# A change to a kernel

A Trainium2 kernel in raw Bass. Each change is traced through the code before it is run; then its result is given, and at the end why.

## The inputs

From the reference program:

~~~python
D_MODEL = 1024
BATCH = 1
SEQ = 128
DEPTH = 1
DEC_BATCH = 1
DEC_SEQ = 512
PAST_LEN = 128
GRID_W = 64
SSD_EXPAND = 2
SSD_D_INNER = SSD_EXPAND * D_MODEL
SSD_HEADDIM = 64
SSD_HEADS = SSD_D_INNER // SSD_HEADDIM
SSD_GROUPS = 8
D_STATE = 128
CONV_W = 5
CHUNK = 128
XBC_DIM = SSD_D_INNER + 2 * SSD_GROUPS * D_STATE
N_HEADS = 16
N_KV_HEADS = 4
HEAD_DIM = D_MODEL // N_HEADS
Q_BLOCK = 128
ROPE_THETA = 10000.0
N_KEYS = 128
N_EXPERTS = N_KEYS * N_KEYS
PEER_HEADS = 8
PEER_TOPK = 16
PEER_DQ = 256
TOK_BLOCK = 128
EPS = 1e-6
IN_SIZES = (SSD_D_INNER, XBC_DIM, SSD_HEADS, SSD_HEADS, N_HEADS * HEAD_DIM,
            N_KV_HEADS * HEAD_DIM, N_KV_HEADS * HEAD_DIM, D_MODEL, D_MODEL)
IN_DIM = SSD_D_INNER + XBC_DIM + 2 * SSD_HEADS + N_HEADS * HEAD_DIM + 2 * N_KV_HEADS * HEAD_DIM + 2 * D_MODEL
kernel_name = "hybrid_ssd_gqa_peer_diffusion_step"
~~~

The reference program's inputs, by name, type and shape:

~~~text
x_prompt: float32 [1, 128, 1024]
x_sample: float32 [1, 512, 1024]
cache_k: float32 [1, 1, 128, 4, 64]
cache_v: float32 [1, 1, 128, 4, 64]
state_ssm_fwd: float32 [1, 1, 32, 64, 128]
state_ssm_bwd: float32 [1, 1, 32, 64, 128]
c: float32 [1, 1024]
c_ctx: float32 [1024]
w_ada: float32 [1, 1024, 6144]
b_ada: float32 [1, 6144]
norm1_w: float32 [1, 1024]
norm2_w: float32 [1, 1024]
w_in: float32 [1, 1024, 9792]
conv_w: float32 [1, 5, 4096]
conv_b: float32 [1, 4096]
a_log_f: float32 [1, 32]
a_log_b: float32 [1, 32]
dt_bias_f: float32 [1, 32]
dt_bias_b: float32 [1, 32]
d_skip: float32 [1, 32]
ssd_norm_w: float32 [1, 2048]
w_ssd_out: float32 [1, 2048, 1024]
q_norm_w: float32 [1, 64]
k_norm_w: float32 [1, 64]
w_attn_out: float32 [1, 1024, 1024]
w_o: float32 [1, 1024, 1024]
w_pq: float32 [1, 1024, 2048]
peer_keys: float32 [1, 8, 2, 128, 128]
peer_u: float32 [1, 16384, 1024]
peer_v: float32 [1, 16384, 1024]
final_norm_w: float32 [1024]
~~~

## The kernel

This version passes the check below. Parts that the changes do not touch are left out, as marked.

~~~python
from contextlib import ExitStack
import concourse.bass as bass
from concourse import mybir
F32 = mybir.dt.float32
F32R = mybir.dt.float32r
U32 = mybir.dt.uint32
BF16 = mybir.dt.bfloat16
ALU = mybir.AluOpType
ACT = mybir.ActivationFunctionType
AX = mybir.AxisListType
P = 128
D = 1024
KD = D // P
T = 640
NT = T // P
TH = T // 2
EPS = 1e-6
UC = 256
# ... lines 19 to 21 left out
NH, NKV, HD = 16, 4, 64
# ... lines 23 to 34 left out
N_TOK = 6
# ... lines 36 to 47 left out
U_TOK = 0
U_SSD = U_TOK + N_TOK
# ... lines 50 to 60 left out
class Stream:
    def __init__(self, nc, K):
        self.nc, self.K = nc, K
    def load(self, sp, n, slot):
        K = self.K
# ... lines 66 to 69 left out
    def hi(self, act, n, slot, tensor_through=True):
        K = self.K
        act.wait_ge(K.w_loaded[slot], (n - slot + 2) * 8)
        if tensor_through:
            act.wait_ge(K.hilo_free, n + 1)
        self.nc.scalar.activation(K.whi[slot][:, :], K.raw[slot][:, :], ACT.Copy).then_inc(K.w_hi_done, 1)
    def lo(self, dve, n, slot):
        K = self.K
        dve.wait_ge(K.w_hi_done, n + 1)
        self.nc.vector.tensor_tensor(K.wlo[slot][:, :], K.raw[slot][:, :], K.whi[slot][:, :].bitcast(F32),
                                     ALU.subtract).then_inc(K.w_lo_done, 1)
    def ready(self, pe, n):
        pe.wait_ge(self.K.w_lo_done, n + 1)
def mm3(nc, out, lhs, rhs, first, last):
    (lh, ll), (rh, rl) = lhs, rhs
    nc.tensor.matmul(out, lh, rh, start=first, stop=False)
    nc.tensor.matmul(out, lh, rl, start=False, stop=False)
    return nc.tensor.matmul(out, ll, rh, start=False, stop=last)
def phase_modulate(nc, K, ctx):
    S = Stream(nc, K)
    sem = K.phase_semaphores(ctx)
    sb = lambda n, s, d=F32: ctx.enter_context(nc.sbuf_tensor(n, s, d))
    qt, kt = K.QT[:, :, :].rearrange("p k t -> p (k t)"), K.KT[:, :, :].rearrange("p k t -> p (k t)")
    ada = ([K.raw[0], K.raw[1], qt[:, 0:8 * UC], qt[:, 8 * UC:16 * UC], kt[:, 0:8 * UC]]
# ... lines 94 to 100 stand in the diff
    rstd = sb("rstd", [P, NT])
    b_col = sb("b_col", [P, 48])
# ... lines 103 to 112 stand in the diff
    sq_done = sem("m_sq"); ms_done = sem("m_ms"); rt_done = sem("m_rt"); rstd_done = sem("m_rstd")
    xn_done = sem("m_xn"); xT_done = sem("m_xT"); xT_ev = sem("m_xT_ev"); dt_mm = sem("m_dt_mm"); dt_ev = sem("m_dt_ev"); hf_done = sem("m_hf"); hhi_done = sem("m_hhi"); hlo_done = sem("m_hlo")
    dtw_in = sem("m_dtw_in"); dtw_hi = sem("m_dtw_hi"); dtw_lo = sem("m_dtw_lo")
    row_done = sem("m_row_done"); col_done = sem("m_col"); modc_done = sem("m_modc"); scale_done = sem("m_scale")
    block = K.block
    @block.sync
    def _(sp):
        K.enter(sp)
        sp.dma_start(cT[:, :, :], K.c_cols).then_inc(c_in, 16)
        sp.dma_start(xt[:, :, :], K.x.rearrange("(t p) d -> p t d", p=P)).then_inc(x_in, 16)
        for u in range(8):
            sp.dma_start(ada[u][:, :], K.w_ada[u]).then_inc(ada_in[u], 16)
        sp.dma_start(dtw[:, :], K.w_dt).then_inc(dtw_in, 16)
        sp.wait_ge(ada_used, 1)
# ... lines 127 to 131 left out
    def _(pool):
        K.enter(pool)
        nc.gpsimd.memset(K.ident[:, :], 0.0).then_inc(zeroed, 1)
        nc.gpsimd.memset(K.ones[:, :], 1.0).then_inc(zeroed, 1)
# ... lines 136 to 138 left out
        nc.gpsimd.affine_select(out=K.tri_le[:, :], in_=K.ones[:, :], compare_op=ALU.is_ge, fill=0.0, base=0,
                                pattern=[[1, P]], channel_multiplier=-1).then_inc(iota_done, 1)
        nc.gpsimd.affine_select(out=K.tri_gt[:, :], in_=K.ones[:, :], compare_op=ALU.is_gt, fill=0.0, base=0,
                                pattern=[[-1, P]], channel_multiplier=1).then_inc(iota_done, 1)
        nc.gpsimd.affine_select(out=K.tri_ge[:, :], in_=K.ones[:, :], compare_op=ALU.is_ge, fill=0.0, base=0,
                                pattern=[[-1, P]], channel_multiplier=1).then_inc(iota_done, 1)
        nc.gpsimd.affine_select(out=K.tri_lt[:, :], in_=K.ones[:, :], compare_op=ALU.is_gt, fill=0.0, base=0,
                                pattern=[[1, P]], channel_multiplier=-1).then_inc(iota_done, 1)
        nc.gpsimd.iota(K.iota[:, :], pattern=[[1, P]], base=0, channel_multiplier=0,
                       allow_small_or_imprecise_dtypes=True).then_inc(iota_done, 1)
        K.leave(pool)
    @block.scalar
    def _(act):
# ... lines 152 to 157 left out
        for t in range(NT):
            if t:
                act.wait_ge(sq_done, t)
            nc.scalar.activation(sq, xt[:, t, :], ACT.Square, accum_out=ssq[:, t:t + 1]).then_inc(sq_done, 1)
        act.wait_ge(ms_done, 1)
        nc.scalar.activation(rstd[:, :], ssq[:, :], ACT.Sqrt).then_inc(rt_done, 1)
        for t in range(NT):
            for h in range(2):
                act.wait_ge(xT_done, 2 * t + h + 1)
                nc.scalar.activation(xT[:, 4 * h:4 * h + 4, t * P:(t + 1) * P], ps_x[t % 3][h][:, :, :], ACT.Copy).then_inc(xT_ev, 1)
# ... lines 168 to 185 stand in the diff
        K.enter(dve)
        def split(kd):
            dve.wait_ge(hf_done, 2 * kd + 2)
            nc.vector.tensor_copy(K.hT[0][:, kd, :], xT[:, kd, :]).then_inc(hhi_done, 1)
            dve.wait_ge(hhi_done, kd + 1)
            nc.vector.tensor_tensor(K.hT[1][:, kd, :], xT[:, kd, :], K.hT[0][:, kd, :].bitcast(F32), ALU.subtract).then_inc(hlo_done, 1)
        nc.vector.memset(ps_row[:, :], 0.0).then_inc(row_zero, 1)
        dve.wait_ge(sq_done, NT)
        nc.vector.tensor_scalar(ssq[:, :], ssq[:, :], 1.0 / D, EPS, ALU.mult, ALU.add).then_inc(ms_done, 1)
# ... lines 195 to 197 left out
        for t in range(NT):
            nc.vector.tensor_scalar(xt[:, t, :], xt[:, t, :], rstd[:, t:t + 1], None, ALU.mult).then_inc(xn_done, 1)
        dve.wait_ge(small, 32)
        dve.wait_ge(col_done, 1)
        for b in range(2):
            nc.vector.tensor_tensor(modc[:, 8 * b:8 * b + 8, :].rearrange("p (j h) c -> p j h c", h=2),
                                    ps_col[:, 2 * b:2 * b + 2, :].rearrange("p h (j x) -> p j h x", j=4)[:, :, :, 0:2],
                                    b_col[:, 8 * b:8 * b + 8].rearrange("p (j h) -> p j h", h=2).unsqueeze(3).to_broadcast([P, 4, 2, 2]),
                                    ALU.add).then_inc(modc_done, 1)
        dve.wait_ge(modc_done, 2)
        nc.vector.tensor_copy(K.add1[:, :, :], modc[:, 0:8, :]).then_inc(scale_done, 1)
        nc.vector.tensor_scalar(K.mul1[:, :, :], modc[:, 8:16, :], 1.0, None, ALU.add).then_inc(scale_done, 1)
        dve.wait_ge(scale_done, 2)
# ... lines 211 to 222 stand in the diff
        pe.sem_inc(K.hilo_free, 2)
        def transposes(t):
            pe.wait_ge(xn_done, t + 1)
            for h in range(2):
                if t >= 3:
                    pe.wait_ge(xT_ev, 2 * (t - 3) + h + 1)
                for k in range(4):
                    kd = 4 * h + k
                    mm = nc.tensor.transpose(ps_x[t % 3][h][:, k, :], xt[:, t, kd * P:(kd + 1) * P], K.ident[:, :])
                mm.then_inc(xT_done, 1)
# ... lines 233 to 236 left out
        pe.wait_ge(row_zero, 1)
        for b in range(2):
            for j in range(4):
                pe.wait_ge(ada_in[4 * b + j], 16)
            for k in range(KD):
                for j in range(4):
                    mm = nc.tensor.matmul(ps_row[32 * j:32 * j + 2, b * UC:(b + 1) * UC], K.silu_c[:, k, :],
                                          ada[4 * b + j][:, k * UC:(k + 1) * UC], start=(k == 0), stop=(k == KD - 1))
            pe.drain().then_inc(ada_used, 1)
        pe.wait_ge(row_done, 1)
# ... lines 247 to 262 stand in the diff
    sem = K.phase_semaphores(ctx)
    sb = lambda n, s, d=F32: ctx.enter_context(nc.sbuf_tensor(n, s, d))
# ... lines 265 to 275 stand in the diff
    xdt = sb("xdt", [P, NT, 64]); ax = sb("ax", [P, NT, 64]); ex = sb("ex", [P, NT, 64])
# ... lines 277 to 288 left out
    ada_in = [sem(f"t_ada_in{j}") for j in range(4)]; ada_used = sem("t_ada_used")
    row_zero = sem("t_row_zero"); row_ev = sem("t_row_ev"); grow_done = sem("t_grow")
    mm_done = sem("t_mm"); sq_done = sem("t_sq"); ms_done = sem("t_ms"); rt_done = sem("t_rt"); x_read = sem("t_x_read")
    v_done = sem("t_v"); src_done = sem("t_src"); ck_done = sem("t_ck"); k0_done = sem("t_k0"); tr_done = sem("t_tr"); tr_ev = sem("t_tr_ev")
    modc_done = sem("t_modc"); scale_done = sem("t_scale")
    dt_mm = sem("t_dt_mm"); chain = sem("t_chain"); ex_done = sem("t_ex"); ax_done = sem("t_ax")
    na_done = sem("t_na"); dtA_done = sem("t_dtA"); cum_mm = sem("t_cum_mm"); cum_exp = sem("t_cum_exp")
    k_out = sem("t_k_out"); v_out = sem("t_v_out"); g_out = sem("t_g_out")
    bc = lambda ap: ap.partition_broadcast(P).rearrange("p o h -> p (o h)")
# ... lines 298 to 304 stand in the diff
            n = NT * (2 * i + 1) + AT[t]
            if n < NT * N_TOK:
                follows.setdefault((n // NT, n % NT), []).append(chunk(i, t))
            else:
                tail.append(chunk(i, t))
    ORDER = [g for u in range(N_TOK) for t in range(NT) for g in follows.get((u, t), [])] + tail
    turn = {g: n for n, g in enumerate(ORDER)}
    block = K.block
    @block.sync
    def _(sp):
        K.enter(sp)
# ... lines 316 to 323 stand in the diff
        sp.dma_start(nega[:, 32:64], bc(K.a_log_b)).then_inc(par_in, 16)
        sp.dma_start(wq[:, :], bc(K.q_norm_w)).then_inc(nrm_in, 16)
# ... lines 326 to 332 stand in the diff
        sp.wait_ge(brow_zero, 1)
        for j in range(4):
            for i, part in enumerate((2, 5)):
                sp.dma_start(b_row[32 * j:32 * j + 2, i * UC:(i + 1) * UC],
                             K.b_ada[:, part * D + j * UC:part * D + (j + 1) * UC].partition_broadcast(2).rearrange("a o d -> a (o d)")).then_inc(brow_in, 16)
        S.load(sp, 3, 1)
        ada_load(1)
# ... lines 340 to 348 left out
        sp.wait_ge(v_done, 1)
        sp.dma_start(K.out_new_v, K.vals[:, 0, :]).then_inc(v_out, 16)
        sp.wait_ge(grow_done, 1)
        for j in range(4):
            for i in range(2):
                sp.dma_start(K.gates[0:2, i * D + j * UC:i * D + (j + 1) * UC], b_row[32 * j:32 * j + 2, i * UC:(i + 1) * UC]).then_inc(g_out, 16)
# ... lines 355 to 358 left out
        K.leave(sp)
# ... lines 360 to 365 stand in the diff
            for f in range(2):
# ... lines 367 to 373 left out
    def _(act):
        K.enter(act)
        def square(i, t):
            act.wait_ge(mm_done, NT * i + t + 1)
            n = (QH if i < 2 else KH) * HD
            nc.scalar.activation(sq[t % 2][:, 0:n], ps[t][:, 0:n], ACT.Square).then_inc(sq_done, 1)
            if i == 2:
                nc.scalar.activation(K.vals[:, t, :], ps[t][:, n:2 * UC], ACT.Copy).then_inc(v_done, 1)
# ... lines 382 to 386 left out
        def evacuate(g):
# ... lines 388 to 391 left out
            else:
                i, t = (g - 1) // NT, (g - 1) % NT
                cols = slice(t * P, (t + 1) * P)
                out = K.QT[:, 4 * i:4 * i + 4, cols] if i < 2 else K.KT[:, :, cols]
            nc.scalar.activation(out, ps_t[n % 2][:, :, :], ACT.Copy).then_inc(tr_ev, 1)
        act.wait_ge(par_in, 64)
# ... lines 398 to 409 stand in the diff
            if i == 0:
# ... lines 411 to 414 left out
            square(i, 3)
# ... lines 416 to 428 stand in the diff
            for t in range(2, NT):
                evacuate(chunk(i, t))
            if i < PAIRS - 1:
                S.hi(act, 2 * i + 4, 0)
        K.leave(act)
    @block.vector
    def _(dve):
# ... lines 436 to 442 left out
        def normed(i, t):
# ... lines 444 to 452 left out
            if i == 2:
                dve.wait_ge(v_done, t + 1)
            nc.vector.tensor_tensor(heads(x), heads(ps[t][:, 0:n * HD]), s.unsqueeze(2).to_broadcast([P, n, HD]),
                                    ALU.mult).then_inc(x_read, 1)
            dve.wait_ge(x_read, c + 1)
            if turn[g] >= 3 and g >= 4:
                dve.wait_ge(tr_done, turn[g - 3] + 1)
            kd = o[:, :].rearrange("p (h c d) -> p h c d", h=KH, c=2)
            if t == 0:
# ... lines 462 to 464 left out
                else:
# ... lines 466 to 468 left out
                    nc.vector.tensor_copy(kd[:, :, 1, :], heads(kn0[:, :])).then_inc(src_done, 1)
# ... lines 470 to 475 left out
            qo = (o[:, :] if i < 2 else kd[:, :, 0, :]).rearrange("p (h a f d) -> p h a f d" if i < 2 else "p h (a f d) -> p h a f d", a=2, f=2, d=16)
            for f, (j, op) in enumerate(((0, ALU.subtract), (1, ALU.add))):
                link(nc.vector.tensor_tensor(t1[:, 0:n], a, tab(0, j), ALU.mult))
                link(nc.vector.tensor_tensor(t2[:, 0:n], b, tab(1, 1 - j), ALU.mult))
                last = nc.vector.tensor_tensor(qo[:, :, :, f, :], t1[:, 0:n], t2[:, 0:n], op)
                if f == 0 or i == 2:
                    link(last)
                else:
# ... lines 484 to 489 stand in the diff
        dve.wait_ge(par_in, 64)
        dve.wait_ge(dt_mm, 1)
# ... lines 492 to 498 stand in the diff
        link(nc.vector.tensor_tensor(sr[:, :, :], ex[:, :, :], pl[:, :, :], ALU.mult))
# ... lines 500 to 505 left out
        dve.wait_ge(na_done, 1)
# ... lines 507 to 522 stand in the diff
                dve.wait_ge(tr_done, turn[COLS] + 1)
                for b in range(2):
                    nc.vector.tensor_tensor(modc[:, 8 * b:8 * b + 8, :].rearrange("p (j h) c -> p j h c", h=2),
                                            ps_t[turn[COLS] % 2][:, 2 * b:2 * b + 2, :].rearrange("p h (j x) -> p j h x", j=4)[:, :, :, 0:2],
                                            b_col[:, 24 + 8 * b:32 + 8 * b].rearrange("p (j h) -> p j h", h=2).unsqueeze(3).to_broadcast([P, 4, 2, 2]),
                                            ALU.add).then_inc(modc_done, 1)
                dve.wait_ge(modc_done, 2)
# ... lines 530 to 537 left out
        dve.wait_ge(ada_used, 4)
        nc.vector.tensor_tensor(b_row[:, :], ps_row[:, :], b_row[:, :], ALU.add).then_inc(grow_done, 1)
        K.leave(dve)
    @block.tensor
    def _(pe):
        K.enter(pe)
        def rows(b):
            for j in range(4):
                pe.wait_ge(ada_in[j], 16 * (b + 1))
            for kd in range(KD):
                for j in range(4):
                    nc.tensor.matmul(ps_row[32 * j:32 * j + 2, b % 2 * UC:(b % 2 + 1) * UC], K.silu_c[:, kd, :],
                                     ada[j][:, kd * UC:(kd + 1) * UC], start=(kd == 0), stop=(kd == KD - 1))
            pe.drain().then_inc(ada_used, 1)
        def transposes(g):
# ... lines 553 to 561 left out
            for j in range(4):
                if g == 0:
                    src = ckd[:, j, :, :].rearrange("p c d -> p (c d)")
                else:
# ... lines 566 to 576 stand in the diff
                for kd in range(KD):
                    mm = mm3(nc, ps[t][:, s * UC:(s + 1) * UC], (K.hT[0][:, kd, tc], K.hT[1][:, kd, tc]),
                             (wh[:, kd, :], wl[:, kd, :]), kd == 0, kd == KD - 1)
                if s == 1:
                    mm.then_inc(mm_done, 1)
                if t == NT - 1:
# ... lines 583 to 601 stand in the diff
        unit(3)
        pe.wait_ge(row_ev, 1)
        rows(2)
        unit(4)
# ... lines 606 to 611 stand in the diff
    S = Stream(nc, K)
    sem = K.phase_semaphores(ctx)
    sb = lambda n, s, d=F32: ctx.enter_context(nc.sbuf_tensor(n, s, d))
    SCALE = float(HD) ** -0.5
    STEPS = [(hp, qt) for hp in range(NH // 2) for qt in range(1, NT)]
    PARTS = [(hp, half) for hp in range(NH // 2) for half in range(2)]
    BEGIN = {4 * hp + 2 * half: i for i, (hp, half) in enumerate(PARTS)}
    END = {4 * hp + 2 * half + 1: i for i, (hp, half) in enumerate(PARTS)}
    J = len(STEPS)
# ... lines 621 to 626 left out
    part_of = lambda j: 2 * STEPS[j][0] + (STEPS[j][1] > 2)
    first = lambda j: STEPS[j][1] == 1
# ... lines 629 to 634 stand in the diff
    sc_done = sem("a_sc"); mx_done = sem("a_mx"); nb_done = sem("a_nb"); exp_done = sem("a_exp"); rc_done = sem("a_rc")
    pn_done = sem("a_pn"); pT_done = sem("a_pT"); ptev = sem("a_ptev"); pv_done = sem("a_pv"); oev = sem("a_oev")
# ... lines 637 to 643 stand in the diff
        sp.wait_ge(silu_done, g + 1)
        sp.dma_start(K.xc_dram[g], xc[g % 2][:, :, :].rearrange("p m t -> p (m t)")).then_inc(xc_out[g % 2], 16)
# ... lines 646 to 660 left out
    def _(pool):
        K.enter(pool)
        nc.gpsimd.memset(cin[:, :, :], 0.0).then_inc(zero, 1)
        K.clear_previous(pool)
# ... lines 665 to 671 stand in the diff
                pe.wait_ge(exp_done, 2 * j)
            def score(e, at, n, q_tile, key):
                rows = slice(64 * e, 64 * e + 64)
                return nc.tensor.matmul(ps_s[:, e, at:at + n], K.QT[rows, hp, q_tile * P:(q_tile + 1) * P],
                                        K.KT[rows, hp // 2, key:key + n], start=True, stop=True)
            for e in range(2):
                score(e, 0, 512, qt, P)
            if first(j):
# ... lines 680 to 695 left out
        def pv(i):
            hp, half = PARTS[i]
            kv = slice((hp // 2) * HD, (hp // 2 + 1) * HD)
            rows = [slice(64 * e, 64 * e + 64) for e in range(2)]
# ... lines 700 to 708 left out
        def piece(p):
            m, half = p // 2, p % 2
            u = m // 2
            if p % 4 == 0:
                S.ready(pe, U_SSD + u)
            if half == 0 and m:
                pe.wait_ge(cin_done, m)
            wh, wl = (x[u % 2][:, :].rearrange("p (k c) -> p k c", k=KD) for x in (K.whi, K.wlo))
            ah, al = K.hT
            cols = slice((m % 2) * P, (m % 2 + 1) * P)
            for k in range(4 * half, 4 * half + 4):
                for lhs, rhs, f, l in ((wh, ah, k == 0, False), (wh, al, False, False), (wl, ah, False, k == KD - 1)):
                    for h in range(2):
# ... lines 722 to 737 stand in the diff
        K.leave(pe)
    @block.vector
    def _(dve):
# ... lines 741 to 780 left out
        for j in range(J + 2):
            if j - 2 in END and j < J + 1:
                output(END[j - 2])
            if j < J:
                maxima(j)
            if 1 <= j < J:
                for w in range(TAPS[0]):
                    convolve(j - 1, w)
# ... lines 789 to 794 stand in the diff
                for w in range(TAPS[0], CW):
# ... lines 796 to 799 left out
        K.last_output = lambda dve: output(len(PARTS) - 1)
        K.last_convolution = last_convolution
        K.leave(dve)
    @block.scalar
    def _(act):
# ... lines 805 to 816 left out
        def evacuate(j, e):
# ... lines 818 to 826 left out
            nc.scalar.activation(PT[i % 2][:, e, 4, at:at + P], last_turn, ACT.Copy).then_inc(ptev, 1)
# ... lines 828 to 852 left out
        K.last_silu = lambda act: silu(GROUPS - 1)
        K.leave(act)
    K.last_store, K.xc_out = (lambda sp: store_xc(sp, GROUPS - 1)), xc_out
    K.all_sums, K.outputs_copied = pv_done, oev
def phase_attn_out(nc, K, ctx):
    S = Stream(nc, K)
    sem = K.phase_semaphores(ctx)
    sb = lambda n, s, d=F32: ctx.enter_context(nc.sbuf_tensor(n, s, d))
    oT = [sb(f"g_oT{i}", [P, KD, T], F32R) for i in range(2)]
    yb = [sb(f"g_yb{i}", [P, 4, TH]) for i in range(2)]
    ps = [[ctx.enter_context(nc.psum_tensor(f"g_ps{s}{i}", [P, TH], F32)) for i in range(4)] for s in range(2)]
# ... lines 864 to 884 left out
    def _(pe):
        K.enter(pe)
        for i in range(N_AT):
# ... lines 888 to 891 left out
            wh, wl = (x[s][:, :].rearrange("p (k c) -> p k c", k=KD) for x in (K.whi, K.wlo))
# ... lines 893 to 937 left out
    K.yb_evicted, K.yb_out = ev_done, out_done
def phase_ssd(nc, K, ctx):
    S = Stream(nc, K)
    sem = K.phase_semaphores(ctx)
    sb = lambda n, s, d=F32: ctx.enter_context(nc.sbuf_tensor(n, s, d))
    pb = lambda n, s: ctx.enter_context(nc.psum_tensor(n, s, F32))
    XW = HPG * HP
    STEPS = GROUPS * NT
# ... lines 946 to 983 left out
    PIECES = [(u, i) for u in range(N_ZG) for i in range(NT if u % 2 == 0 else 4)]
    def pieces_by(q):
        last = len(PIECES) - 4
# ... lines 987 to 1118 left out
    def _(pe):
# ... lines 1120 to 1169 left out
        def piece(u, i):
            s = u % 2
            if i == 0:
                S.ready(pe, U_ZG + u)
            wh, wl = (x[s][:, :].rearrange("p (k c) -> p k c", k=KD) for x in (K.whi, K.wlo))
            if s == 0:
                n, tc = u // 2 * NT + i, slice(i * P, (i + 1) * P)
                if n:
                    pe.wait_ge(z_copied, n)
                for k in range(KD):
                    mm = mm3(nc, ps_z[:, :], (K.hT[0][:, k, tc], K.hT[1][:, k, tc]), (wh[:, k, :], wl[:, k, :]),
                             k == 0, k == KD - 1)
                mm.then_inc(z_mm, 1)
            else:
                m, half = i // 2, i % 2
                n = u // 2 * 2 + m
                if half == 0 and n:
                    pe.wait_ge(g_copied, n)
                cols = slice(m * P, (m + 1) * P)
                for k in range(4 * half, 4 * half + 4):
                    for lhs, rhs, first, last in ((wh, K.hT[0], k == 0, False), (wh, K.hT[1], False, False),
                                                  (wl, K.hT[0], False, k == KD - 1)):
                        for h in range(2):
                            mm = nc.tensor.matmul(ps_g[:, h, 0:TH], lhs[:, k, cols], rhs[:, k, h * TH:(h + 1) * TH],
                                                  start=first, stop=last)
                if half:
                    mm.then_inc(g_mm, 1)
# ... lines 1197 to 1370 left out
def phase_ssd_out(nc, K, ctx):
    S = Stream(nc, K)
    sem = K.phase_semaphores(ctx)
    sb = lambda n, s, d=F32: ctx.enter_context(nc.sbuf_tensor(n, s, d))
# ... lines 1375 to 1378 left out
    K.merged_hi_last = sb("o_mhl", [P, 2, T], F32R)
# ... lines 1380 to 1385 left out
    K.merged_hi = sb("o_mh", [P, 6, T], F32R)
    ps = [[ctx.enter_context(nc.psum_tensor(f"o_ps{s}{i}", [P, 512], F32)) for i in range(4)] for s in range(2)]
# ... lines 1388 to 1405 left out
    def _(sp):
        K.enter(sp)
        def rows(g):
            if g >= 3:
                sp.wait_ge(tr_done, 4 * (g - 2))
            sp.dma_start(y[g % 3][:, :, :], K.y_dram[:, g * GW:(g + 1) * GW].rearrange("(t p) c -> p t c", p=P)).then_inc(y_in[g % 3], 16)
# ... lines 1412 to 1585 left out
    K.all_products, K.merged_split = mm_done, ml
def phase_mix_out(nc, K, ctx):
    S = Stream(nc, K)
    sem = K.phase_semaphores(ctx)
    sb = lambda n, s, d=F32: ctx.enter_context(nc.sbuf_tensor(n, s, d))
# ... lines 1591 to 1600 left out
    ps = [ctx.enter_context(nc.psum_tensor(f"x_ps{t}", [P, 2 * UC], F32)) for t in range(NT)]
    ps_x = [ctx.enter_context(nc.psum_tensor(f"x_px{i}", [P, 4, P], F32)) for i in range(3)]
# ... lines 1603 to 1628 left out
    def _(pe):
# ... lines 1630 to 1639 left out
        for n in range(U_O, U_PQ):
            i, s = (n - U_O) // 2, n % 2
            S.ready(pe, n)
            wh, wl = (w[s][:, :].rearrange("p (k c) -> p k c", k=KD) for w in (K.whi, K.wlo))
# ... lines 1644 to 1667 left out
    def _(act):
# ... lines 1669 to 1677 left out
        def modulated(t):
            for h in range(2):
                n = half(t, h)
                act.wait_ge(tr_done, n + 1)
                for k in range(4):
                    kd = 4 * h + k
# ... lines 1684 to 1743 left out
def phase_route(nc, K, ctx):
    S = Stream(nc, K)
    sem = K.phase_semaphores(ctx)
    sb = lambda n, s, d=F32: ctx.enter_context(nc.sbuf_tensor(n, s, d))
# ... lines 1748 to 1764 left out
    ps_S = ctx.enter_context(nc.psum_tensor("r_psS", [P, 2, TS], F32))
    ps_D = [ctx.enter_context(nc.psum_tensor(f"r_psD{m}", [P, TD], F32)) for m in range(2)]
    ps = [ps_S[:, 0, :], ps_D[0][:, :], ps_S[:, 1, :], ps_D[1][:, :]]
    ps_k = [ctx.enter_context(nc.psum_tensor(f"r_pk{i}", [P, 2, 2, NKEYS], F32)) for i in range(3)]
    ps_u = [ctx.enter_context(nc.psum_tensor(f"r_pu{m}", [P, TD], F32)) for m in range(2)]
    ps_t = ps_u[1][:, :].rearrange("p (r c) -> p r c", r=3)
# ... lines 1771 to 1794 left out
    def _(pool):
        K.enter(pool)
        for h in range(LOOKED_UP):
# ... lines 1798 to 1805 left out
            pair = found.rearrange("p (c t) n -> p c t n", c=2)
# ... lines 1807 to 1812 left out
    def _(pe):
        K.enter(pe)
        def queries(h, s):
# ... lines 1816 to 1818 left out
            wh, wl = (w[s][:, :].rearrange("p (k c) -> p k c", k=KD) for w in (K.whi, K.wlo))
# ... lines 1820 to 1922 left out
    def _(dve):
# ... lines 1924 to 1972 left out
        def look_up(h):
# ... lines 1974 to 1980 left out
            pair = found.rearrange("p (c t) n -> p c t n", c=2)
# ... lines 1982 to 2002 left out
def phase_gates(nc, K, ctx):
    sem = K.phase_semaphores(ctx)
    sb = lambda n, s, d=F32: ctx.enter_context(nc.sbuf_tensor(n, s, d))
    TB, Q, HOT = 64, 8, 3
    STEPS, BLOCKS = TB // Q, TD // TB
# ... lines 2008 to 2014 left out
    ps = [[ctx.enter_context(nc.psum_tensor(f"e_ps{u}{i}", [P, Q // 2, P], F32)) for i in range(2)] for u in range(2)]
    ps_iota = ctx.enter_context(nc.psum_tensor("e_iota", [P, P], F32))
    iota_done = sem("e_iota_done"); id_done = sem("e_id"); row_mm = sem("e_row_mm"); row_done = sem("e_row")
    hot_done = sem("e_hot"); weighted = sem("e_weighted"); mm_done = sem("e_mm"); ev_done = sem("e_ev")
    out = K.g_out
    K.ae_in = sem("p_ae_in"); K.ve_in = [sem("p_ve_in0"), sem("p_ve_in1")]
    K.gate_products, K.gates_copied, K.rows_copied, K.last_gates = mm_done, ev_done, row_done, stage[(BLOCKS - 1) % 2]
    block = K.block
    @block.sync
    def _(sp):
# ... lines 2025 to 2031 left out
        for b in range(G_PAIRED):
            sp.wait_ge(ev_done, 2 * STEPS * (b + 1))
            rows = K.g_pairs[:, :, b].rearrange("n j i t -> j n (i t)")
# ... lines 2035 to 2060 left out
    def _(pe):
        K.enter(pe)
        def rows(t):
            if t:
                pe.wait_ge(row_done, 2 * t)
            for k in range(KD):
                o = ps_h[k // 4][:, k % 4, :]
                nc.tensor.matmul(o, K.h2S[0][:, k, t * P:(t + 1) * P], identr[:, :], start=True, stop=False)
                mm = nc.tensor.matmul(o, K.h2S[1][:, k, t * P:(t + 1) * P], identr[:, :], start=False, stop=True)
            mm.then_inc(row_mm, 1)
# ... lines 2071 to 2102 left out
def phase_experts(nc, K, ctx):
    sem = K.phase_semaphores(ctx)
    sb = lambda n, s, d=F32: ctx.enter_context(nc.sbuf_tensor(n, s, d))
    TB = 64
    CYCLE, LEAD = 6, 4
    PART = (0, 3, 6, 8, 10, 12)
    R = N_PLAIN
    early_of = lambda r: ((r - LEAD) // CYCLE, (r - LEAD) % CYCLE) if LEAD <= r < R - LEAD else None
    COUNT = [4 if early_of(r) is None else (5, 5, 5, 4, 5, 4)[early_of(r)[1]] for r in range(R)]
# ... lines 2112 to 2228 left out
    def _(pe):
        K.enter(pe)
        def hidden(r):
            slot = slot_of(u_unit(r))
            pe.wait_ge(K.w_lo_done, u_unit(r) + 1)
            wh, wl = (x[slot][:, :].rearrange("p (k c) -> p k c", k=KD) for x in (K.whi, K.wlo))
# ... lines 2235 to 2243 left out
        def output(r):
# ... lines 2245 to 2247 left out
            first, last = r == 0, r == R - 1
# ... lines 2249 to 2328 left out
    def _(dve):
# ... lines 2330 to 2338 left out
        def gated(n, a):
            dve.wait_ge(g_in[n % 2], 32 * (n // 2 + 1))
            for c in range(2):
                rows = a[:, c, :].rearrange("p (b t) -> p b t", t=TB)
# ... lines 2343 to 2374 left out
        for r in range(R):
            first = COUNT[r] - 2
# ... lines 2377 to 2447 left out
def run_phase(nc, K, phase, begins=True, ends=True):
    if begins:
        K.new_ctx, K.new_sems, K.phases_left = ExitStack(), [], K.phases_run
        K.phases_run += 1
    phases_left, sem_ctx, sems = K.phases_left, K.new_ctx, K.new_sems
    def phase_semaphores(ctx):
        def sem(name):
            sems.append(sem_ctx.enter_context(nc.semaphore(name)))
            return sems[-1]
        return sem
    def clear_previous(pool):
        if begins:
            for s in K.previous_sems:
                pool.sem_clear(s)
    def enter(engine):
        if begins and phases_left:
            engine.wait_ge(K.left, 5 * phases_left)
    def leave(engine):
        if ends:
            engine.drain().then_inc(K.left, 1)
    K.phase_semaphores, K.clear_previous, K.enter, K.leave = phase_semaphores, clear_previous, enter, leave
    with ExitStack() as ctx:
        phase(nc, K, ctx)
    if ends:
        K.previous_ctx.close()
        K.previous_ctx, K.previous_sems = K.new_ctx, K.new_sems
def build(nc, K):
    ctx = ExitStack()
    with ctx:
        sb = lambda n, s, d=F32: ctx.enter_context(nc.sbuf_tensor(n, s, d))
        sem = lambda n: ctx.enter_context(nc.semaphore(n))
        K.raw = [sb(f"w_raw{i}", [P, 8 * UC]) for i in range(2)]
        K.whi = [sb(f"w_hi{i}", [P, 8 * UC], F32R) for i in range(2)]
        K.wlo = [sb(f"w_lo{i}", [P, 8 * UC], F32R) for i in range(2)]
        K.w_loaded = [sem("w_loaded0"), sem("w_loaded1")]
        K.previous_ctx, K.previous_sems = ExitStack(), []
        K.left, K.phases_run = sem("phases_left"), 0
        K.block = ctx.enter_context(nc.Block())
        K.w_hi_done, K.w_lo_done, K.hilo_free = (sem(n) for n in ("w_hi_done", "w_lo_done", "hilo_free"))
        K.ident, K.ones, K.iota = sb("ident", [P, P]), sb("ones", [P, P]), sb("iota", [P, P])
        K.tri_le, K.tri_gt, K.tri_ge, K.tri_lt = (sb(n, [P, P]) for n in ("tri_le", "tri_gt", "tri_ge", "tri_lt"))
        K.mul1, K.add1, K.mul2, K.add2 = (sb(n, [P, KD, 2]) for n in ("mul1", "add1", "mul2", "add2"))
        K.silu_c = sb("silu_c", [P, KD, 2])
        K.ssq = sb("ssd_ssq", [P, NT, GROUPS])
        K.dt, K.dtA = sb("dt", [P, NT, 64]), sb("dtA", [P, NT, 64])
        K.decay = sb("decay", [P, 6, NT * HEADS])
        with ExitStack() as h_ctx:
            K.hT = [h_ctx.enter_context(nc.sbuf_tensor(f"hT{i}", [P, KD, T], F32R)) for i in range(2)]
            with ExitStack() as o:
                K.QT = o.enter_context(nc.sbuf_tensor("QT", [P, KD, T], F32))
# ... lines 2498 to 2505 stand in the diff
        K.so_free = sem("so_free")
        with ExitStack() as m:
            K.merged = m.enter_context(nc.sbuf_tensor("merged", [P, KD, T], F32))
        K.merged_lo = sb("merged_lo", [P, KD, T], F32R)
        with ExitStack() as yc:
            K.yT = [yc.enter_context(nc.sbuf_tensor(f"yT{i}", [P, DI // P, T], F32R)) for i in range(2)]
            run_phase(nc, K, phase_ssd_out, ends=False)
        K.h2D = [sb(f"h2D{i}", [P, KD, TD], F32R) for i in range(2)]
        flat = K.merged[:, :, :].rearrange("p k t -> p (k t)")
        K.hrow, K.ysum = (flat[:, i * NTS * D:(i + 1) * NTS * D].rearrange("p (t d) -> p t d", t=NTS) for i in range(2))
        K.sidx, K.sgate = (flat[:, 4 * D + i * NTS * SLOTS:4 * D + (i + 1) * NTS * SLOTS].bitcast(d).rearrange("p (t s) -> p t s", t=NTS)
                           for i, d in enumerate((U32, F32)))
        K.g_out = [sem("g_out0"), sem("g_out1")]
        K.gathered = [sem(f"gathered{b}") for b in range(RING)]
# ... lines 2520 to 2529 left out
        run_phase(nc, K, phase_experts, begins=False)
# ... lines 2531 to 2534 left out
def kernel(**inputs):
# ... lines 2536 to 2541 left out
    z, xs, bc, cc, dtw, qkv, ga, gb = np.split(w_in, [2048, 4096, 5120, 6144, 6208, 7744, 8768], axis=1)
# ... lines 2543 to 2581 left out
    K = Shared()
# ... lines 2583 to 2590 left out
        setattr(K, name, nc.dram_tensor(name, shape, F32, kind="Internal").ap())
# ... lines 2592 to 2597 left out
~~~

## The check

Each version is built for the chip and then run in the instruction-level simulator with its race detector on. The run must end, and the outputs must be finite and agree with the reference within bounds. A version can fail by a data race, a semaphore race, a deadlock, NaN or inf, wrong values, a read of memory that it has not written, or a refusal by the build. The simulator fills memory that was never written with NaN and refuses most reads of bytes that still belong to an earlier tile.

## Change 1, to the kernel above

~~~diff
--- before.py
+++ after.py
@@ -94,7 +94,6 @@
            + [sb(f"m_ada{i}", [P, 8 * UC]) for i in range(3)])
     dtw = sb("m_dtw", [P, KD * 64])
     cT = sb("cT", [P, KD, 2])
-    xt = sb("xt", [P, NT, D])
     xT = sb("xT", [P, KD, T])
     sq = xT[:, :, :].rearrange("p k t -> p (k t)")[:, 0:D]
     ssq = sb("ssq", [P, NT])
@@ -103,10 +102,14 @@
     n1 = sb("n1", [P, KD])
     row = sb("m_row", [P, 2 * UC])
     modc = sb("modc", [P, 16, 2])
+    with ExitStack() as x_ctx:
+        xt = x_ctx.enter_context(nc.sbuf_tensor("xt", [P, NT, D], F32))
+    dtwh, dtwl = sb("m_dtwh", [P, KD * 64], F32R), sb("m_dtwl", [P, KD * 64], F32R)
     dtT = K.decay[:, :, :].rearrange("p r x -> p (r x)")
-    ps_row = ctx.enter_context(nc.psum_tensor("ps_row", [P, 2 * UC], F32))
-    ps_col = ctx.enter_context(nc.psum_tensor("ps_col", [P, 4, P], F32))
-    ps_x = [[ctx.enter_context(nc.psum_tensor(f"ps_x{b}{i}", [P, 4, P], F32)) for i in range(2)] for b in range(3)]
+    quarters = lambda bank: bank[:, :].rearrange("p (a c) -> p a c", a=4)
+    ps_row, ps_col = K.bank[5], quarters(K.bank[6])
+    ps_x = [[quarters(K.bank[b]) for b in pair] for pair in ((0, 1), (2, 3), (4, 7))]
+    ps_dt = [K.bank[6], K.bank[7]]
     small = sem("m_small"); c_in = sem("m_c_in"); x_in = sem("m_x_in")
     ada_in = [sem(f"m_ada_in{u}") for u in range(8)]; ada_used = sem("m_ada_used"); row_zero = sem("m_row_zero")
     silu_done = sem("m_silu"); ident_done = sem("m_ident"); iota_done = sem("m_iota"); zeroed = sem("m_zeroed")
@@ -168,18 +171,19 @@
         act.wait_ge(ada_used, 2)
         nc.scalar.activation(row[:, :], ps_row[:, :], ACT.Copy).then_inc(row_done, 1)
         act.wait_ge(dtw_in, 16)
-        nc.scalar.activation(K.whi[1][:, 0:KD * 64], dtw[:, :], ACT.Copy).then_inc(dtw_hi, 1)
+        act.wait_ge(xT_done, 2 * NT)
+        nc.scalar.activation(dtwh[:, :], dtw[:, :], ACT.Copy).then_inc(dtw_hi, 1)
+        S.hi(act, 0, 0)
         act.wait_ge(xT_ev, 2 * NT)
         act.wait_ge(scale_done, 4)
         for kd in range(KD):
             for g, cols in ((group(0), slice(0, P)), (group(1), slice(P, T))):
                 nc.scalar.activation(xT[:, kd, cols], xT[:, kd, cols], ACT.Identity, scale=K.mul1[:, kd, g:g + 1],
                                      bias=K.add1[:, kd, g:g + 1]).then_inc(hf_done, 1)
-            if kd == 3:
-                S.hi(act, 0, 0)
+        S.hi(act, 1, 1)
         act.wait_ge(dt_mm, 1)
         for h in range(2):
-            nc.scalar.activation(dtT[0:64, h * TH:(h + 1) * TH], ps_x[0][h][:, :, :].rearrange("p a c -> p (a c)")[0:64, 0:TH], ACT.Copy).then_inc(dt_ev, 1)
+            nc.scalar.activation(dtT[0:64, h * TH:(h + 1) * TH], ps_dt[h][0:64, 0:TH], ACT.Copy).then_inc(dt_ev, 1)
         K.leave(act)
     @block.vector
     def _(dve):
@@ -211,12 +215,14 @@
         for g in range(2):
             nc.vector.tensor_tensor(K.mul1[:, :, g], K.mul1[:, :, g], n1[:, :], ALU.mult).then_inc(scale_done, 1)
         dve.wait_ge(dtw_hi, 1)
-        nc.vector.tensor_tensor(K.wlo[1][:, 0:KD * 64], dtw[:, :], K.whi[1][:, 0:KD * 64].bitcast(F32), ALU.subtract).then_inc(dtw_lo, 1)
+        nc.vector.tensor_tensor(dtwl[:, :], dtw[:, :], dtwh[:, :].bitcast(F32), ALU.subtract).then_inc(dtw_lo, 1)
+        S.lo(dve, 0, 0)
         for kd in range(KD):
             split(kd)
-            if kd == 6:
-                S.lo(dve, 0, 0)
+        S.lo(dve, 1, 1)
         K.leave(dve)
+    K.x_turned, K.ada_taken, K.steps_split, K.steps_moved, K.lows_done = xT_done, ada_used, dtw_lo, dt_ev, hlo_done
+    K.steps_mm, K.masks_made = dt_mm, iota_done
     @block.tensor
     def _(pe):
         K.enter(pe)
@@ -247,16 +253,23 @@
         for c in range(4):
             mm = nc.tensor.transpose(ps_col[:, c, :], row[:, c * P:(c + 1) * P], K.ident[:, :])
         mm.then_inc(col_done, 1)
-        dtwh, dtwl = (x[1][:, 0:KD * 64].rearrange("p (k c) -> p k c", k=KD) for x in (K.whi, K.wlo))
+        dth, dtl = (x[:, :].rearrange("p (k c) -> p k c", k=KD) for x in (dtwh, dtwl))
         pe.wait_ge(dtw_lo, 1)
         pe.wait_ge(xT_ev, 2 * NT)
+        pe.wait_ge(modc_done, 2)
+        S.ready(pe, 0)
+        wh, wl = (x[0][:, :].rearrange("p (k c) -> p k c", k=KD) for x in (K.whi, K.wlo))
         for kd in range(KD):
             pe.wait_ge(hlo_done, kd + 1)
-            for lhs, rhs, first, last in ((dtwh, K.hT[0], kd == 0, False), (dtwh, K.hT[1], False, False), (dtwl, K.hT[0], False, kd == KD - 1)):
+            for lhs, rhs, first, last in ((dth, K.hT[0], kd == 0, False), (dth, K.hT[1], False, False), (dtl, K.hT[0], False, kd == KD - 1)):
                 for h in range(2):
-                    mm = nc.tensor.matmul(ps_x[0][h][:, :, :].rearrange("p a c -> p (a c)")[0:64, 0:TH], lhs[:, kd, :],
-                                          rhs[:, kd, h * TH:(h + 1) * TH], start=first, stop=last)
-        mm.then_inc(dt_mm, 1)
+                    mm = nc.tensor.matmul(ps_dt[h][0:64, 0:TH], lhs[:, kd, :], rhs[:, kd, h * TH:(h + 1) * TH], start=first, stop=last)
+            if kd == KD - 1:
+                mm.then_inc(dt_mm, 1)
+            for t in range(NT):
+                tc = slice(t * P, (t + 1) * P)
+                mm3(nc, K.bank[t][:, 0:UC], (K.hT[0][:, kd, tc], K.hT[1][:, kd, tc]), (wh[:, kd, :], wl[:, kd, :]), kd == 0, kd == KD - 1)
+        pe.drain().then_inc(K.hilo_free, 1)
         K.leave(pe)
 def phase_tokens(nc, K, ctx):
     S = Stream(nc, K)
@@ -265,11 +278,10 @@
     PAIRS = N_TOK // 2
     QH, KH = 8, NKV
     PARTS = (3, 4, 2, 5)
-    ps = [ctx.enter_context(nc.psum_tensor(f"t_ps{t}", [P, 2 * UC], F32)) for t in range(NT)]
-    ps_row = ctx.enter_context(nc.psum_tensor("t_row", [P, 2 * UC], F32))
+    ps, ps_row = K.bank[0:NT], K.bank[NT]
     dtT = K.decay[:, :, :].rearrange("p r x -> p (r x)")
-    ps_dt = ps_row[:, 0:NT * 64].rearrange("p (t c) -> p t c", t=NT)
-    ps_t = [ctx.enter_context(nc.psum_tensor(f"t_pt{i}", [P, 4, P], F32)) for i in range(2)]
+    ps_dt = K.bank[7][:, 0:NT * 64].rearrange("p (t c) -> p t c", t=NT)
+    ps_t = [K.bank[NT + 1 + i][:, :].rearrange("p (a c) -> p a c", a=4) for i in range(2)]
     ps_cum = [ps_t[i][:, :, :].rearrange("p a c -> p (a c)")[:, 0:3 * NT * HEADS].rearrange("p (r x) -> p r x", r=3) for i in range(2)]
     ada = [sb(f"t_ada{j}", [P, KD * UC]) for j in range(4)]
     bias = sb("dt_bias", [P, 64]); nega = sb("nega", [P, 64])
@@ -298,7 +310,7 @@
     chunk = lambda i, t: 1 + NT * i + t
     COLS = 1 + NT * PAIRS
     AT = (4, 5, 7, 8, 9)
-    follows = {(1, 0): [0], (2, 1): [COLS]}
+    follows = {(1, NT - 1): [0], (2, 1): [COLS]}
     tail = []
     for i in range(PAIRS):
         for t in range(NT):
@@ -316,8 +328,15 @@
         def ada_load(b):
             if b:
                 sp.wait_ge(ada_used, b)
+            else:
+                sp.wait_ge(K.ada_taken, 2)
             for j in range(4):
+                if b == 0 and j == 3:
+                    sp.wait_ge(K.steps_split, 1)
+                    sp.wait_ge(K.lows_done, 3)
                 sp.dma_start(ada[j][:, :], K.w_ada[4 * PARTS[b] + j]).then_inc(ada_in[j], 16)
+        ada_load(0)
+        sp.wait_ge(K.lows_done, KD)
         sp.dma_start(bias[:, 0:32], bc(K.dt_bias_f)).then_inc(par_in, 16)
         sp.dma_start(bias[:, 32:64], bc(K.dt_bias_b)).then_inc(par_in, 16)
         sp.dma_start(nega[:, 0:32], bc(K.a_log_f)).then_inc(par_in, 16)
@@ -326,7 +345,6 @@
         sp.dma_start(wk[:, :], bc(K.k_norm_w)).then_inc(nrm_in, 16)
         sp.dma_start(cs[:, :, :, :], K.rope).then_inc(nrm_in, 16)
         sp.dma_start(ck[:, :], K.cache_k).then_inc(ck_in, 16)
-        ada_load(0)
         sp.dma_start(K.vals[:, NT, :], K.cache_v).then_inc(cv_in, 16)
         sp.dma_start(b_col[:, :], K.b_ada_cols).then_inc(small, 16)
         sp.dma_start(n2[:, :], K.norm2_cols).then_inc(small, 16)
@@ -360,6 +378,7 @@
     @block.gpsimd
     def _(pool):
         K.enter(pool)
+        pool.wait_ge(K.x_turned, 2 * NT)
         nc.gpsimd.memset(b_row[:, :], 0.0).then_inc(brow_zero, 1)
         pool.wait_ge(nrm_in, 48)
         for n, w in enumerate((wq, wk)):
@@ -398,12 +417,10 @@
         nc.scalar.activation(nega[:, :], nega[:, :], ACT.Exp).then_inc(na_done, 1)
         act.wait_ge(ax_done, 1)
         nc.scalar.activation(ex[:, :, :], ax[:, :, :], ACT.Exp, scale=-1.0).then_inc(ex_done, 1)
-        act.wait_ge(dt_mm, 1)
-        S.hi(act, 1, 1)
+        S.hi(act, 2, 0)
         act.wait_ge(cum_mm, 2)
         for j in range(2):
             nc.scalar.activation(K.decay[:, 3 * j:3 * j + 3, :], ps_cum[j], ACT.Exp).then_inc(cum_exp, 1)
-        S.hi(act, 2, 0)
         for i in range(PAIRS):
             square(i, 0)
             square(i, 1)
@@ -416,13 +433,16 @@
             root(i, 2)
             evacuate(chunk(i, 0))
             square(i, 4)
-            S.hi(act, 2 * i + 3, 1)
+            if i < PAIRS - 1:
+                S.hi(act, 2 * i + 3, 1)
             if i == 0:
                 act.wait_ge(ada_used, 2)
                 nc.scalar.activation(row[:, :], ps_row[:, :], ACT.Copy).then_inc(row_ev, 1)
             root(i, 3)
             evacuate(chunk(i, 1))
             root(i, 4)
+            if i == PAIRS - 1:
+                S.hi(act, U_SSD + 1, 1)
             if i == 0:
                 act.wait_ge(modc_done, 2)
                 act.sem_inc(tr_ev, 1)
@@ -484,6 +504,8 @@
                     last.then_inc(src_done, 1)
             if i == 2:
                 nc.vector.tensor_copy(kd[:, :, 1, :], kd[:, :, 0, :]).then_inc(src_done, 1)
+        nc.vector.memset(ps_row[:, :], 0.0).then_inc(row_zero, 1)
+        dve.wait_ge(K.steps_mm, 1)
         dve.wait_ge(ck_in, 16)
         for c in range(2):
             nc.vector.tensor_copy(ckd[:, :, c, :], heads(ck[:, :])).then_inc(ck_done, 1)
@@ -492,7 +514,6 @@
         b3 = bias[:, :].unsqueeze(1).to_broadcast([P, NT, 64])
         link(nc.vector.tensor_tensor(xdt[:, :, :], ps_dt, b3, ALU.add))
         nc.vector.scalar_tensor_tensor(ax[:, :, :], xdt[:, :, :], -1.0, xdt[:, :, :], ALU.mult, ALU.max).then_inc(ax_done, 1)
-        nc.vector.memset(ps_row[:, :], 0.0).then_inc(row_zero, 1)
         dve.wait_ge(ex_done, 1)
         link(nc.vector.tensor_scalar(s2[:, :, :], ex[:, :, :], 2.0, None, ALU.add))
         link(nc.vector.reciprocal(pl[:, :, :], s2[:, :, :]))
@@ -507,16 +528,16 @@
         link(nc.vector.tensor_scalar(nega[:, :], nega[:, :], -1.0, None, ALU.mult))
         nc.vector.tensor_tensor(K.dtA[:, :, :], K.dt[:, :, :], nega[:, :].unsqueeze(1).to_broadcast([P, NT, 64]),
                                 ALU.mult).then_inc(dtA_done, 1)
-        S.lo(dve, 1, 1)
+        S.lo(dve, 2, 0)
         dve.wait_ge(cum_exp, 2)
         for r, d in ((1, 0), (4, 1)):
             v = K.decay[:, r, :].rearrange("p (c h) -> p c h", c=NT)
             link(nc.vector.tensor_tensor(v, v, K.dt[:, :, d * 32:(d + 1) * 32], ALU.mult))
-        S.lo(dve, 2, 0)
         for i in range(PAIRS):
             for t in range(4):
                 normed(i, t)
-            S.lo(dve, 2 * i + 3, 1)
+            if i < PAIRS - 1:
+                S.lo(dve, 2 * i + 3, 1)
             normed(i, 4)
             if i == 0:
                 dve.wait_ge(small, 32)
@@ -566,11 +587,23 @@
                     src = (row if g == COLS else qr[g % 3])[:, j * P:(j + 1) * P]
                 mm = nc.tensor.transpose(ps_t[n % 2][:, j, :], src, K.ident[:, :])
             mm.then_inc(tr_done, 1)
+        def first_piece():
+            S.ready(pe, U_SSD)
+            pe.wait_ge(x_read, NT * (PAIRS - 1) + 2)
+            pe.wait_ge(v_done, 2)
+            wh, wl = (x[0][:, :].rearrange("p (k c) -> p k c", k=KD)[:, :, 0:P] for x in (K.whi, K.wlo))
+            for k in range(KD // 2):
+                for lhs, rhs, first in ((wh, K.hT[0], k == 0), (wh, K.hT[1], False), (wl, K.hT[0], False)):
+                    for h in range(2):
+                        nc.tensor.matmul(ps[h][:, 0:TH], lhs[:, k, :], rhs[:, k, h * TH:(h + 1) * TH], start=first, stop=False)
         def unit(u):
             i, s = u // 2, u % 2
             S.ready(pe, u)
             wh, wl = (x[s][:, :].rearrange("p (k c) -> p k c", k=KD) for x in (K.whi, K.wlo))
             for t in range(NT):
+                if u == 1 and t == NT - 1:
+                    sums()
+                    pe.wait_ge(cum_exp, 2)
                 if s == 0 and i:
                     pe.wait_ge(x_read, NT * (i - 1) + t + 1)
                 tc = slice(t * P, (t + 1) * P)
@@ -583,19 +616,20 @@
                     pe.drain().then_inc(K.hilo_free, 1)
                 for g in follows.get((u, t), []):
                     transposes(g)
+        def sums():
+            pe.wait_ge(K.masks_made, 5)
+            pe.wait_ge(dtA_done, 1)
+            for j, tris in enumerate(((K.tri_le, K.tri_gt, K.ones), (K.tri_ge, K.tri_lt, K.ones))):
+                for r, tri in enumerate(tris):
+                    mm = nc.tensor.matmul(ps_cum[j][:, r, :], tri[:, :], K.dtA[:, :, j * 32:(j + 1) * 32],
+                                          start=True, stop=True)
+                mm.then_inc(cum_mm, 1)
+        pe.wait_ge(row_zero, 1)
+        rows(0)
+        pe.wait_ge(K.steps_moved, 2)
         for t in range(NT):
             mm = nc.tensor.transpose(ps_dt[:, t, :], dtT[0:64, t * P:(t + 1) * P], K.ident[0:64, 0:64])
         mm.then_inc(dt_mm, 1)
-        unit(0)
-        pe.wait_ge(dtA_done, 1)
-        for j, tris in enumerate(((K.tri_le, K.tri_gt, K.ones), (K.tri_ge, K.tri_lt, K.ones))):
-            for r, tri in enumerate(tris):
-                mm = nc.tensor.matmul(ps_cum[j][:, r, :], tri[:, :], K.dtA[:, :, j * 32:(j + 1) * 32],
-                                      start=True, stop=True)
-            mm.then_inc(cum_mm, 1)
-        pe.wait_ge(row_zero, 1)
-        rows(0)
-        pe.wait_ge(cum_exp, 2)
         unit(1)
         rows(1)
         unit(2)
@@ -606,6 +640,8 @@
         unit(5)
         rows(3)
         for g in tail:
+            if g == tail[-1]:
+                first_piece()
             transposes(g)
         K.leave(pe)
 def phase_attention(nc, K, ctx):
@@ -629,6 +665,7 @@
     prob = [sb(f"a_p{i}", [P, 2, KW]) for i in range(2)]; prob0 = sb("a_pfirst", [P, 2, P])
     PT = [sb(f"a_pT{i}", [P, 2, NT, 2 * P]) for i in range(2)]; PT0 = sb("a_pTfirst", [P, 2, P])
     nb = sb("a_nb", [P, J, 2, 2]); nmax = sb("a_nmax", [P, J, 2, 2]); sm = sb("a_sum", [P, J, 2, 2]); rc = sb("a_rc", [P, J, 2, 2])
+    ps_p = ctx.enter_context(nc.psum_tensor("c_pp", [P, 2, 512], F32))
     ps_s = ctx.enter_context(nc.psum_tensor("a_ps", [P, 2, 2 * 512], F32))
     ps_t = ctx.enter_context(nc.psum_tensor("a_pst", [P, 4, P], F32))
     ps_o = ctx.enter_context(nc.psum_tensor("a_pso", [P, 512], F32))
@@ -637,7 +674,6 @@
     cin = sb("c_in", [P, 2, WI])
     xc = [sb(f"c_xc{i}", [P, 4, WC]) for i in range(2)]
     cw = sb("c_w", [P, 32, CW]); cb = sb("c_b", [P, 32])
-    ps_p = ctx.enter_context(nc.psum_tensor("c_pp", [P, 2, 512], F32))
     par_in = sem("c_par"); zero = sem("c_zero"); pj_mm = sem("c_pj"); cin_done = sem("c_cin_done"); cv = sem("c_cv")
     conv_done = sem("c_conv"); silu_done = sem("c_silu"); xc_out = [sem("c_out0"), sem("c_out1")]
     def store_xc(sp, g):
@@ -665,7 +701,6 @@
         K.leave(pool)
     @block.tensor
     def _(pe):
-        K.enter(pe)
         def qk(j):
             hp, qt = STEPS[j]
             if j:
@@ -722,16 +757,18 @@
                         mm = nc.tensor.matmul(ps_p[:, h, 0:TH], lhs[:, k, cols], rhs[:, k, h * TH:(h + 1) * TH], start=f, stop=l)
             if half:
                 mm.then_inc(pj_mm, 1)
+        piece(1)
+        K.enter(pe)
         for j in range(J + 1):
             if j < J:
                 qk(j)
             if j:
                 transposes(j - 1, 0)
-            if j < J:
+            if 1 <= j < J:
                 piece(2 * j)
             if j:
                 transposes(j - 1, 1)
-            if j < J:
+            if 1 <= j < J:
                 piece(2 * j + 1)
             if j - 1 in END:
                 pv(END[j - 1])
@@ -789,6 +826,8 @@
             if j < J:
                 normalise(j, 0)
                 normalise(j, 1)
+            if j == 1:
+                S.lo(dve, U_SSD + 1, 1)
             if j in LO_AT and j < J:
                 S.lo(dve, U_SSD + LO_AT[j] + 2, LO_AT[j] % 2)
             if 1 <= j < J:
@@ -2498,8 +2537,10 @@
                 with ExitStack() as kv:
                     K.KT = kv.enter_context(nc.sbuf_tensor("KT", [P, NKV, T + PAST], F32))
                     K.vals = kv.enter_context(nc.sbuf_tensor("vals", [P, NT + 1, NKV * HD], F32))
-                    for phase in (phase_modulate, phase_tokens):
-                        run_phase(nc, K, phase)
+                    with ExitStack() as banks:
+                        K.bank = [banks.enter_context(nc.psum_tensor(f"t_bank{i}", [P, 2 * UC], F32)) for i in range(8)]
+                        run_phase(nc, K, phase_modulate, ends=False)
+                        run_phase(nc, K, phase_tokens, begins=False)
                     run_phase(nc, K, phase_attention, ends=False)
                 run_phase(nc, K, phase_attn_out, begins=False)
             run_phase(nc, K, phase_ssd)
~~~

### Trace

1. Hunks in order.
- `xt` moves into `x_ctx`, closed at once. `dtwh`/`dtwl` (2 KiB each) are allocated after it, over its bytes. Modulate's PSUM becomes `K.bank[0..7]`: row 5, col 6, `ps_x` (0,1),(2,3),(4,7), `ps_dt` 6,7.
- Modulate ACT: `xT_done` wait, `dtwh` copy, hi(0) earlier, hi(1) added, `ps_dt` read.
- Modulate DVE: `dtwl`, lo(0), lo(1); semaphores exported.
- Modulate PE: dt products on banks 6,7, unit 0 on banks 0-4, `hilo_free` +1.
- Tokens: banks 0-4, row 5, `ps_t` 6,7, `ps_dt` 7; chunk 0 moves to (1,4); sync loads reordered; Pool waits `x_turned`.
- Tokens ACT/DVE: hi/lo shifted, hi(7) later, lo(7) removed, row memset earlier.
- Tokens PE: `first_piece`, `sums` inside unit 1, unit 0 gone.
- Attention: `ps_p` allocated first, `piece(1)` before `enter`, lo(7) at j=1. Build: modulate and tokens merged.

2. Is `dtwh` written while `xt` is still used? ACT waits `xT_done >= 10`, the last transpose group. Matmuls complete in program order, as the Trainium skill's TensorE page states. The Square reads and DVE scalings of `xt` precede those transposes through `sq_done` and `xn_done`. `dtwl` follows `dtw_hi`. Both writes are ordered.

3. Modulate PSUM. Bank 6 held `ps_col`, read by DVE: `pe.wait_ge(modc_done, 2)` precedes the dt products. Bank 7 was `ps_x[2][1]`, and banks 0-4 were the other turns: `xT_ev >= 10` covers all ten copies. Eight open groups at kd=0..7 occupy banks 0-4, 6 and 7, each alone in its bank, so no `start` clears another's bits. Unit 1 later starts columns 256-511 of banks 0-4; unit 0's groups are finished, and their data survives the clear.

4. Weight counters. PE starts `hilo_free` at 2, enough for hi(0) and hi(1). The drain after unit 0 makes 3, as hi(2) needs. Unit 1 makes 4 for hi(3), and unit 5 makes 8 for hi(7). `S.ready(pe,0)` needs lo(0), which waits only for hi(0); ACT reaches that before the `scale_done` wait. `raw[1]` was used by block b=0, and `sp.wait_ge(ada_used, 1)` precedes the weight loads. The loads of units 0 to 2 are not printed, nor is the body of `load`. hi(1) no longer needs `dt_mm`, because `whi[1]` no longer holds dt weights.

5. Tokens now starts without a barrier. Offsets from the phase base: `m_ada` 0-24576, `dtw` to 26624, `cT` to 26688, `xT` (20480) to 47168. Tokens' `ada[0..2]` cover 0-24576, the last modulate weights; `K.ada_taken >= 2` follows the drain of both row blocks. `ada[3]` covers 24576-32768: `dtw`, `cT`, and 6080 bytes of `xT`, kd 0,1 and part of 2 at 2560 each. `steps_split >= 1` and `lows_done >= 3` cover those. `cT` feeds the SiLU which the row products used.

6. `bias`, `nega`, `xdt`, `ax`, `ex` cover 32768-37120, inside `xT`; `sp.wait_ge(K.lows_done, KD)` orders the DMA. ACT's `ex` write follows `ax_done`. Could a later token buffer hit `dtwh`/`dtwl` near 49.6-53.7 KiB while PE multiplies kd=7? `lows_done >= 8` does not order that read. DVE has `steps_mm >= 1` first. For the DMA targets and for `b_row`, whose memset waits only for `x_turned`, the positions are in lines left out. This stays an unsettled exposure.

7. Bank 5: DVE's memset in tokens follows its own `col_done` wait, which follows ACT's row copy through `row_done`. `rows(0)` waits `row_zero`. Bank 7: the dt transposes wait `steps_moved >= 2`, so both ACT copies of banks 6 and 7 are over. `dtT` itself is complete at that count.

8. Unit 1, t=4: `sums()` writes banks 6,7 after `dtA_done`, past DVE's read of `ps_dt`. Can it deadlock? DVE reaches dtA from `dt_mm`, `ck_in`, `na_done`, `ex_done`; ACT gives `na_done` and `ex_done` before hi(2) and the `cum_mm` wait. PE needs neither square nor root. ACT's exp then lets PE go past `cum_exp >= 2`, and chunk 0 at (1,4) reuses bank 6 safely. The masks: four selects and an iota are five increments, matching `masks_made >= 5`. ACT's exp overwrites `dtT` only after the transposes and sums.

9. Turns. For i=0, 5+AT is 9,10,12,13,14. Unit 1 t=4 issues 0 then chunk(0,0); (2,0) chunk(0,1); (2,1) COLS; (2,2) chunk(0,2). The order of turns 0,1,2,3 is unchanged, so the `tr_ev` bookkeeping and the extra `sem_inc` still match.

10. hi(7) stands after `evacuate(chunk(2,1))`. That chunk is n=30, so it is in the tail, beyond unit 5. `hilo_free` is 8 by then. `first_piece` precedes only the last tail turn; it waits `w_lo_done >= 7`, `x_read >= 12`, `v_done >= 2`. These are the reads of banks 0 and 1 by normed(2,0), normed(2,1) and ACT. Neither needs the last turn. The printed lines leave out lo(6); hi(6) is the i=1 trip of the unchanged branch.

11. `first_piece` does k=0..3 on columns 0-127 with `start` only at k=0. `piece(1)` has m=0, half=1, k=4..7, no `start`, on `ps_p`. `ps_p` is now the first PSUM tensor after the eight banks close, so h=0,1 are banks 0,1, the same partial sums. Running before `enter`, it touches only those banks, `K.hT`, slot 0 and `pj_mm`. Is `pj_mm` cleared later? `clear_previous` clears modulate and token semaphores; those are still allocated when attention's are made, so `pj_mm` is distinct.

12. The barrier: modulate begins (`phases_run` 1), tokens ends with five leaves, attention waits 5. Counts agree. lo(7) at DVE j=1 needs qk(1), exp(1) and convolution 0. PE needs `w_lo_done >= 8` first at `piece(4)`, j=2, after all of those. `wlo[1]` was last read by unit 5, which hi(7) waited for. Would a load of unit 9 in tokens need lo(7)? The later sync loads are left out, so nothing shows that cycle.

13. Pieces with `1 <= j < J` begin at 2; 0 and 1 are issued earlier, so each m is produced once and `cin_done >= m` holds as numbered.

14. Weighing. No printed line gives a fault. The riskiest new access is the split accumulation in banks 0 and 1, closed by `pe.wait_ge(x_read, NT * (PAIRS - 1) + 2)` with the `v_done` wait and by the allocation order of `ps_p`. Residual risk is a race over `dtwh`/`dtwl` in unseen layout, then a hang on an unseen load. The forecast is a pass.

Verdict before the run: it passes the check (chance of passing: 73 in 100).

### Result

The version read memory that it had not written, or went out of bounds.

~~~text
RuntimeError: Attempt to read data for psum tensor c_pp (id: 9) accessed memory that's potentially conflicting with
  - t_bank0 (line 2541, 
~~~

## Trying a fix

The message, cut after `t_bank0 (line 2541, `, says that a read through `c_pp` met bytes belonging to `t_bank0`. `first_piece` sums k=0..3 through `ps[h]`, which is `K.bank[0]` and `K.bank[1]`. Those tensors close with `banks`. `piece(1)` then runs k=4..7 with no start flag through `ps_p`, so its first matmul reads the old partial sum through a new tensor that has never written it. The change's new `ps_p` line and the `banks` stack set this off: equal addresses do not carry ownership. The tensor that receives k=0..3 must also receive k=4..7 and live until attention ends. Allocating `c_pp` outside `banks`, with banks 0 and 1 as its two halves, keeps the three-dimensional shape that attention uses. `c_pp` has the only sum carried over a tensor's end in the printed lines.

~~~diff
--- before.py
+++ after.py
@@ -666,5 +666,5 @@
     PT = [sb(f"a_pT{i}", [P, 2, NT, 2 * P]) for i in range(2)]; PT0 = sb("a_pTfirst", [P, 2, P])
     nb = sb("a_nb", [P, J, 2, 2]); nmax = sb("a_nmax", [P, J, 2, 2]); sm = sb("a_sum", [P, J, 2, 2]); rc = sb("a_rc", [P, J, 2, 2])
-    ps_p = ctx.enter_context(nc.psum_tensor("c_pp", [P, 2, 512], F32))
+    ps_p = K.pair
     ps_s = ctx.enter_context(nc.psum_tensor("a_ps", [P, 2, 2 * 512], F32))
     ps_t = ctx.enter_context(nc.psum_tensor("a_pst", [P, 4, P], F32))
@@ -2538,9 +2538,12 @@
                     K.KT = kv.enter_context(nc.sbuf_tensor("KT", [P, NKV, T + PAST], F32))
                     K.vals = kv.enter_context(nc.sbuf_tensor("vals", [P, NT + 1, NKV * HD], F32))
-                    with ExitStack() as banks:
-                        K.bank = [banks.enter_context(nc.psum_tensor(f"t_bank{i}", [P, 2 * UC], F32)) for i in range(8)]
-                        run_phase(nc, K, phase_modulate, ends=False)
-                        run_phase(nc, K, phase_tokens, begins=False)
-                    run_phase(nc, K, phase_attention, ends=False)
+                    with ExitStack() as carried:
+                        K.pair = carried.enter_context(nc.psum_tensor("c_pp", [P, 2, 512], F32))
+                        with ExitStack() as banks:
+                            K.bank = ([K.pair[:, i, :] for i in range(2)]
+                                      + [banks.enter_context(nc.psum_tensor(f"t_bank{i}", [P, 2 * UC], F32)) for i in range(2, 8)])
+                            run_phase(nc, K, phase_modulate, ends=False)
+                            run_phase(nc, K, phase_tokens, begins=False)
+                        run_phase(nc, K, phase_attention, ends=False)
                 run_phase(nc, K, phase_attn_out, begins=False)
             run_phase(nc, K, phase_ssd)
~~~

Both halves of the sum now go through one live tensor, so the accumulating read finds its own bytes. PSUM stays at eight banks: two plus six in the merged phases, then two plus attention's four, one and one; `c_pp` closes before `phase_attn_out`. The waits are unchanged. The banks become views, which the printed uses only slice or rearrange. A later race or wait fault in left-out lines, hidden so far, is the main risk, and a pass is likely. Chance of passing: 85 in 100.

The patched version passed the check.

The run confirms that sharing one `c_pp` removes the refusal and that no second fault shows in this check; the patched version was not run on a chip. The patch only quiets the check: the sum lies in the same banks, with the same instructions and waits, and only the tensor that owns banks 0 and 1 differs. It gives up no overlap. "The banks become views" holds for banks 0 and 1 alone. Putting k=0..3 back into attention would also mend it, untested, at the cost of that early half.

## Why change 1 failed

The check states the deciding rule: most reads of bytes that still belong to an earlier tile are refused. The message shows that an accumulation without `start` counts as such a read. In the kernel before the change `piece(0)` and `piece(1)` both wrote `ps_p` within attention, so one tensor held the whole sum.

A chip should not be harmed by this fault (not run). The Trainium skill's PSUM page says the `has_written` bits belong to physical PSUM and are shared by tensors aliasing a bank. That rests on `c_pp` lying on banks 0 and 1; bank 1 follows from allocation order.

On a chip. Only the checker objects to this; by the code and the pages no harm to the result on a chip follows (not run).

The trace in hindsight. The forecast of the trace was wrong. Step 11 reached the place and closed it with "so h=0,1 are banks 0,1, the same partial sums". It took equal addresses for equal ownership, and step 14 counted the allocation order of `ps_p` among what closed its riskiest access. The check's own sentence about bytes that still belong to an earlier tile was the missing test.

Step 3 miscounts: banks 0-4, 6 and 7 hold seven open groups, five for the tokens and two for dt, not eight. Its conclusion of one group per bank stands. Step 6 gives "49.6-53.7 KiB"; those are thousands of bytes, about 48.5 to 52.5 KiB from the phase base. The exposure it left open is not what the message reports, and the patched version passes with those lines unchanged.

To carry over. When an accumulation is split across phases, check that every matmul of the group names the same live PSUM tensor. Under this checker an accumulation without `start` that adds onto an earlier tensor's partial sum through a new tensor on the same bank is refused, even if address and order are right.
